# A change to a kernel

A Trainium2 kernel in Tile. Each change is traced through the code before it is run; then its result is given, and at the end why.

## The inputs

From the reference program:

~~~python
D_MODEL = 1024
BATCH = 1
SEQ = 1024
DEPTH = 1
DEC_BATCH = 8
DEC_SEQ = 4
PAST_LEN = 4096
PAGE_SIZE = 128
HEAD_DIM = 128
SWA_GROUPS = ((128, 1), (512, 4), (2048, 16))
N_SWA = 3
SWA_HEADS = 4
SWA_BAND = 128
GLA_HEADS = 4
GLA_DK = 64
GLA_DV = 128
GLA_RANK = 16
GLA_TAU = 16.0
GLA_CHUNK = 64
MEM_LEN = 256
MEM_HEADS = 4
BRANCH_W = 512
N_BRANCH = 3
D_FF = 2816
ROPE_THETA = 10000.0
EPS = 1e-6
NEG = -1e30
SPLIT_SIZES = (3 * N_SWA * SWA_HEADS * HEAD_DIM,
               GLA_HEADS * GLA_DK,
               GLA_HEADS * GLA_DK,
               GLA_HEADS * GLA_DV,
               GLA_HEADS * GLA_DV,
               GLA_RANK,
               MEM_HEADS * HEAD_DIM)
SPLIT_POINTS = tuple(sum(SPLIT_SIZES[:i + 1]) for i in range(len(SPLIT_SIZES) - 1))
D_IN = sum(SPLIT_SIZES)
kernel_name = 'hybrid_dilated_gla_memory_decode_step'
~~~

The reference program's inputs, by name, type and shape:

~~~text
x_prompt: float32 [1, 1024, 1024]
x_sample: float32 [8, 4, 1024]
mem_prompt: float32 [1, 256, 1024]
cache_swa0: float32 [1, 8, 128, 2, 4, 128]
cache_swa1: float32 [1, 8, 512, 2, 4, 128]
cache_swa2: float32 [1, 8, 2048, 2, 4, 128]
cache_mem_kv: float32 [1, 8, 256, 2, 4, 128]
state_gla: float32 [1, 8, 4, 64, 128]
g_ffn1: float32 [1, 1024]
w_ffn1_in: float32 [1, 1024, 5632]
w_ffn1_out: float32 [1, 2816, 1024]
g_mix: float32 [1, 1024]
w_in: float32 [1, 1024, 6672]
w_gla_a2: float32 [1, 16, 256]
b_gla_a: float32 [1, 256]
g_gla_out: float32 [1, 128]
w_gate: float32 [1, 1024, 3072]
w_branch: float32 [1, 3, 512, 1024]
w_out: float32 [1, 1024, 1024]
g_mem: float32 [1, 1024]
w_mem_kv: float32 [1, 1024, 1024]
g_ffn2: float32 [1, 1024]
w_ffn2_in: float32 [1, 1024, 5632]
w_ffn2_out: float32 [1, 2816, 1024]
g_final: float32 [1024]
~~~

## The kernel

This version passes the check below. Parts that the changes do not touch are left out, as marked.

~~~python
import math
from collections import deque
from contextlib import ExitStack
import numpy as np
import concourse.bass as bass
import concourse.tile as tile
from concourse import mybir
from concourse.masks import make_identity
F32 = mybir.dt.float32
F32R = mybir.dt.float32r
U8 = mybir.dt.uint8
I32 = mybir.dt.int32
# ... lines 13 to 17 left out
D = 1024
KD = D // 128
# ... lines 20 to 23 left out
T = SEQ + NS
NC = 3
C = T // NC
DFF = 2816
NF = DFF // 128
E = 128
H = 4
G = 3
DK = 64
CH = 64
NB = SEQ // 128
# ... lines 35 to 38 left out
DIL = (1, 4, 16)
RES = (1, 4, 8)
COL_Q, COL_K, COL_V = 0, G * H * E, 2 * G * H * E
COL_GQ = 3 * G * H * E
COL_GK = COL_GQ + H * DK
COL_GV = COL_GK + H * DK
COL_GR = COL_GV + H * E
COL_GA = COL_GR + H * E
# ... lines 47 to 53 stand in the diff
def cs(c, nch=NC):
    return slice(c * (T // nch), (c + 1) * (T // nch))
def pieces(n):
    return ((0, 0, 128), (128, 0, 128), (n - 128, 384 - n, 128))
class Core:
    def __init__(self, tc, ctx, A, O):
        self.tc, self.nc, self.A, self.O = tc, tc.nc, A, O
        nc = self.nc
        self.cp = ctx.enter_context(tc.tile_pool(name="consts", bufs=1))
        self.wp = ctx.enter_context(tc.tile_pool(name="weights", bufs=2))
        self.tp = ctx.enter_context(tc.tile_pool(name="temps", bufs=2))
        self.sp = ctx.enter_context(tc.tile_pool(name="slabs", bufs=NSLAB))
        self.pp = ctx.enter_context(tc.tile_pool(name="psum", bufs=4, space=PSUM))
        self.dp = ctx.enter_context(tc.tile_pool(name="scratch", bufs=1, space=DRAM))
# ... lines 68 to 78 left out
        self.streams = [deque() for _ in QUOTA]
        self.later = deque()
    def tick(self):
        for q, s in zip(QUOTA, self.streams):
            for _ in range(q):
                while s:
# ... lines 85 to 89 left out
    def step(self):
        while self.later:
            try:
                next(self.later[0])
                return
            except StopIteration:
                self.later.popleft()
    def finish(self):
        while self.later:
            self.step()
    def flush(self):
        while any(self.streams):
            self.tick()
    def gains(self, names):
        nc = self.nc
        n = sum(self.A[x].shape[1] // 128 for x in names)
        rows = self.cp.tile([n, 128], F32, name="gain_rows")
        cols = self.cp.tile([128, n], F32, name="gain_cols")
        out, i = [], 0
        for x in names:
            m = self.A[x].shape[1] // 128
            nc.scalar.dma_start(rows[i:i + m], self.A[x].rearrange("o (k p) -> (o k) p", p=128))
            out.append(cols[:, i:i + m])
            i += m
        ps = self.aux()[:, :n]
        nc.tensor.transpose(ps, rows, self.ident[:n, :n])
        nc.vector.tensor_copy(cols, ps)
        return out
    def const(self, name, shape, dt=F32):
        t = self.cp.tile(list(shape), dt, name=name)
        self.nc.sync.dma_start(t, self.A[name])
        return t
    def slab(self, name, dt=F32):
        return self.sp.tile([128, T], dt, tag="s", bufs=NSLAB, name=name)
    def t352(self, name):
        return self.tp.tile([128, C], F32, tag="t352", bufs=7, name=name)
    def t264(self, name):
        return self.tp.tile([128, HC], F32, tag="t352", bufs=7, name=name)
# ... lines 128 to 131 left out
    def acc(self):
        return self.pp.tile([128, 512], F32, tag="acc", bufs=4, name="acc")
    def aux(self):
        return self.pp.tile([128, 512], F32, tag="aux", bufs=4, name="aux")
    def raw_weights(self, src, kt, cols):
        raw = self.wp.tile([128, 1024], F32, tag="raw", bufs=WBUFS[0], name="raw")
        self.nc.sync.dma_start(raw[:, :kt * cols].rearrange("p (k c) -> p k c", k=kt), src)
        return raw
    def weights(self, src, kt, cols, slabs=False, raw=None):
        nc = self.nc
        n = kt * cols
        raw = raw or self.raw_weights(src, kt, cols)
        if slabs:
            hi, lo = self.slab("swh", F32R), self.slab("swl", F32R)
        else:
            hi = self.wp.tile([128, 1024], F32R, tag="whi", bufs=WBUFS[1], name="whi")
            lo = self.wp.tile([128, 1024], F32R, tag="wlo", bufs=WBUFS[2], name="wlo")
        nc.scalar.copy(hi[:, :n], raw[:, :n])
        nc.vector.tensor_sub(lo[:, :n], raw[:, :n], hi[:, :n].bitcast(F32))
        hv = hi[:, :n].rearrange("p (k c) -> p k c", k=kt)
        lv = lo[:, :n].rearrange("p (k c) -> p k c", k=kt)
        return [hv[:, i] for i in range(kt)], [lv[:, i] for i in range(kt)]
    def product(self, ps, w, x, first=True, last=True, more=False):
        (wh, wl), (xh, xl) = w, x
        n = len(wh)
        mm = self.nc.tensor.matmul
        for k in range(n):
            mm(ps, wh[k], xh[k], start=first and k == 0, stop=False, skip_group_check=more)
            mm(ps, wh[k], xl[k], start=False, stop=False, skip_group_check=more)
            mm(ps, wl[k], xh[k], start=False, stop=last and k == n - 1, skip_group_check=more)
    def split(self, hi, lo, x, lo_eng=None):
        self.nc.scalar.copy(hi, x)
        (lo_eng or self.nc.gpsimd).tensor_sub(lo, x, hi.bitcast(F32))
# ... lines 165 to 175 left out
    def squares(self, ssq, hv, first):
        nc = self.nc
        if first:
            nc.scalar.activation(ssq, hv, AF.Square)
        else:
            sq = self.tp.tile([128, C], F32, tag="sq", bufs=2, name="sq")[:, :hv.shape[1]]
            nc.scalar.activation(sq, hv, AF.Square)
            nc.gpsimd.tensor_add(ssq, ssq, sq)
    def new_ssq(self, n=C):
        return self.tp.tile([128, C], F32, tag="ssq", bufs=2, name="ssq")[:, :n]
    def rsqrt(self, ssq):
        nc = self.nc
        n = ssq.shape[1]
        y, t = (self.small(f"rq{i}", n) for i in "yt")
        nc.vector.tensor_scalar(t, ssq, 1.0 / D, EPS, op0=ALU.mult, op1=ALU.add)
        nc.gpsimd.tensor_tensor(y, t, self.half.to_broadcast([128, n]), op=ALU.pow)
        return y
    def token_ssq(self, ssq):
        ps = self.aux()[:, :3]
        for i, (t, _, _) in enumerate(pieces(ssq.shape[1])):
            self.nc.tensor.matmul(ps[:, i:i + 1], ssq[:, t:t + 128], self.ones, start=True, stop=True)
        return ps
    def spread(self, parts):
        ps = self.aux()
        at = 0
# ... lines 201 to 206 left out
    def normed(self, h, c, r, g, x):
        nc = self.nc
        for k in range(KD):
            xn = self.t512("xn")[:, :C]
            nc.vector.scalar_tensor_tensor(xn, h[k][:, cs(c)], g[:, k:k + 1], r, op0=ALU.mult, op1=ALU.mult)
            self.split(x[0][k][:, cs(c)], x[1][k][:, cs(c)], xn, nc.vector if k % 2 else nc.gpsimd)
    def norm_steps(self, ssq, then):
        yield
        yield
        yield
        with self.tc.high_priority():
            y = self.rsqrt(self.token_ssq(ssq))
        yield
        yield
        yield
        with self.tc.high_priority():
            r = self.spread([(y[:, i:i + 1], a, b) for i, (_, a, b) in enumerate(pieces(ssq.shape[1]))])
        then(r)
    def pair(self, name, n=KD):
        hi = [self.slab(f"{name}h{i}", F32R) for i in range(n)]
        lo = [self.slab(f"{name}l{i}", F32R) for i in range(n)]
        return hi, lo
def norm_after(k, h, g, x):
    def start(c):
        ssq = k.new_ssq()
        def feature(n):
            k.squares(ssq, h[n][:, cs(c)], n == 0)
            if n == KD - 1:
                if not x:
                    x.append(k.pair("x"))
                k.later.append(k.norm_steps(ssq, lambda r: k.normed(h, c, r, g, x[0])))
        return feature
    return start
def chunk(x, c, nch=NC):
    return [v[:, cs(c, nch)] for v in x[0]], [v[:, cs(c, nch)] for v in x[1]]
class Forms:
    def __init__(self, k):
        self.k = k
        self.three = [[None] * KH, [None] * KH]
        self.last = [[None] * (KH // 2), [None] * (KH // 2)]
        self.normed = [None] * 4
        self.column = {}
    def chunk(self, c, h, r, g, in_place):
# ... lines 250 to 262 stand in the diff
                if i % 2 == 0:
                    self.last[p][i // 2] = k.slab("xs3", F32R)
                js = 5, 6
            else:
                self.three[p][i] = [k.slab("xs0", F32R)]
                js = 0, 1
            for j, kk in zip(js, (i, i + KH)):
                k.split(*self.at(p, i, j), x[kk], nc.gpsimd if kk < KH else nc.vector)
        self.normed[c] = x
    def at(self, p, i, j):
        if j == 6:
            two = self.last[p][i // 2][:, i % 2 * 2 * HC:(i % 2 + 1) * 2 * HC]
            return two[:, :HC], two[:, HC:]
        t = self.three[p][i][{0: 0, 1: 0, 4: 1, 5: 1, 2: 2, 3: 2}[j]]
        n = j % 2 * HC
        return t[:, n:n + HC], t[:, 2 * HC + n:3 * HC + n]
    def sums(self, p):
        k, nc = self.k, self.k.nc
        first, x = self.normed[2 * p:2 * p + 2]
        n = 2 * HC
        for i in range(KH):
            x11, x21, x12, x22 = first[i], first[i + KH], x[i], x[i + KH]
            a = k.slab("xt")
            t2, t1, t3, t4 = (a[:, j * HC:(j + 1) * HC] for j in range(4))
            nc.gpsimd.tensor_sub(t1, x12, x11)
            nc.gpsimd.tensor_sub(t3, x22, x12)
            nc.vector.tensor_sub(t2, x22, t1)
            nc.vector.tensor_sub(t4, x21, t2)
            self.three[p][i].append(k.slab("xs1", F32R))
            s = self.three[p][i][1:]
            k.split(s[1][:, :n], s[1][:, n:], a[:, :n], nc.vector)
            k.split(s[0][:, :n], s[0][:, n:], a[:, n:], nc.gpsimd)
            yield
        self.normed[2 * p:2 * p + 2] = None, None
    def plain(self, c):
        p, js = c // 2, (5, 6) if c % 2 else (0, 1)
        return [[self.at(p, i, j)[part] for j in js for i in range(KH)] for part in range(2)]
    def form(self, p, j):
        return [[self.at(p, i, j)[part] for i in range(KH)] for part in range(2)]
def weight_forms(k, a, b):
    nc = k.nc
    n = KH * 128
    a1, a2, b1, b2 = a[:, :n], a[:, n:2 * n], b[:, :n], b[:, n:2 * n]
    s1, s2, s3, s4 = (k.t512(f"ws{i}") for i in range(1, 5))
    nc.gpsimd.tensor_add(s1, b1, b2)
    nc.gpsimd.tensor_sub(s2, s1, a1)
    nc.gpsimd.tensor_sub(s3, a1, b1)
    nc.gpsimd.tensor_sub(s4, a2, s2)
    out = []
    for i, x in enumerate((a1, a2, s2, s1, s3, b2, s4)):
        if i in (0, 2):
            t = k.wp.tile([128, 1024], F32R, tag="whi", bufs=WBUFS[1], name="whi")
        elif i in (1, 3):
            t = k.wp.tile([128, 1024], F32R, tag="wlo", bufs=WBUFS[2], name="wlo")
        else:
            t = k.slab("swf", F32R)
        k.split(t[:, :n], t[:, n:2 * n], x, nc.vector)
        out.append([[t[:, o + j * 128:o + (j + 1) * 128] for j in range(KH)] for o in (0, n)])
    return out
def pair_products(k, w, x, done, apart=False):
    nc = k.nc
    one, three = [None, None], [None, None]
    keep = [{}, {}]
    def copy(p, name):
        t = keep[p][name] = k.t264(name)
        nc.scalar.copy(t, one[p])
    for n in range(14):
        j, p = (n % 7, n // 7) if apart else (n // 2, n % 2)
        if apart and n in (0, 7):
            while x.normed[2 * p] is not None and k.later:
                k.step()
        if j == 0:
            one[p] = k.acc()[:, :HC]
        if j == 3:
            three[p] = k.acc()[:, :HC]
        ps = k.aux()[:, :HC] if j == 1 else three[p] if j in (3, 6) else one[p]
        k.product(ps, w[j], x.form(p, j), first=j in (0, 1, 3), more=j in (2, 4, 5, 6))
        if j == 0:
            copy(p, "p1")
        elif j == 1:
            done("a1", p, ps, keep[p]["p1"])
        elif j == 2:
            copy(p, "u2")
        elif j == 4:
            copy(p, "u3")
            done("b2", p, three[p], keep[p]["u3"])
        elif j == 5:
            done("b1", p, ps, None)
# ... lines 351 to 374 stand in the diff
    for i in which:
        n = 128 if i < NB else NS
        xt = k.slab("xt")[:n, :D]
        src = k.A["x_prompt"][0, i * 128:(i + 1) * 128] if i < NB else k.A["x_sample"].rearrange("b t d -> (b t) d")
# ... lines 379 to 385 stand in the diff
    nc.gpsimd.memset(sq, 0.0)
    for i in at:
        xt, n, c = rows[i], rows[i].shape[0], i - at[0]
        half = xt[:, :512]
        nc.scalar.activation(k.t512("xjunk")[:n], half, AF.Square, accum_out=sq[:n, c:c + 1])
        half = xt[:, 512:]
        nc.vector.tensor_tensor_reduce(k.t512("xjunk")[:n], half, half, 1.0, 0.0, ALU.mult, ALU.add,
                                       sq[:n, 5 + c:6 + c])
    sq2 = k.small("xsq2", 5)
    with k.tc.high_priority():
        nc.vector.tensor_add(sq2, sq[:, 0:5], sq[:, 5:10])
        y = k.rsqrt(sq2)
    for i in at:
        x.column[i] = y[:rows[i].shape[0], i - at[0]:i - at[0] + 1]
    for at0, at1 in ((0, 4), (4, 5)) if p == 0 else ((5, 8), (8, 9)):
        for f in range(KD):
            ps = k.aux() if f % 2 else k.acc()
            w = 0
            for i in range(at0, at1):
# ... lines 405 to 415 stand in the diff
        t0, t1 = c * HC, (c + 1) * HC
# ... lines 417 to 424 stand in the diff
        k.nc.sync.dma_start(xt[i], k.A["mem_prompt"][0, i * 128:(i + 1) * 128])
    return xt
def mem_kv(k, xt, g, ktd, vd):
    nc, A = k.nc, k.A
    out = k.O["mem_kv_prompt"][0, 0]
    for _ in range(8):
        yield
    ms = k.small("mms", 4)
# ... lines 433 to 441 left out
    for _ in range(4):
# ... lines 443 to 445 left out
    for f in range(0, KD, 2):
        ps = k.aux().rearrange("p (k t) -> p k t", k=2)
        for j in range(2):
            for i in range(2):
                nc.tensor.transpose(ps[:, j, i * 128:(i + 1) * 128], xt[i][:, (f + j) * 128:(f + j + 1) * 128], k.ident)
        xn = k.t512("mxn").rearrange("p (k t) -> p k t", k=2)
        for j in range(2):
            nc.vector.tensor_scalar(xn[:, j], ps[:, j], g[:, f + j:f + j + 1], None, op0=ALU.mult)
        k.split(hi[f // 4][:, f % 4:f % 4 + 2], lo[f // 4][:, f % 4:f % 4 + 2], xn, nc.vector)
        yield
    xh = [hi[f // 4][:, f % 4] for f in range(KD)]
    xl = [lo[f // 4][:, f % 4] for f in range(KD)]
# ... lines 458 to 464 stand in the diff
        kt = k.t352("mkt")[:, :MEM]
        nc.scalar.copy(kt, ps)
        nc.sync.dma_start(ktd[h * E:(h + 1) * E], kt)
        yield
        pt = k.aux()
        for i in range(2):
            nc.tensor.transpose(pt[:, i * 128:(i + 1) * 128], kt[:, i * 128:(i + 1) * 128], k.ident)
        for i in range(2):
            nc.vector.tensor_copy(ktok[i][:, h * E:(h + 1) * E], pt[:, i * 128:(i + 1) * 128])
    for i in range(2):
# ... lines 475 to 481 stand in the diff
            k.product(pv[i], ([x[:, t] for x in xh[f:f + 2]], [x[:, t] for x in xl[f:f + 2]]), (wh, wl),
                      first=f == 0, last=f == KD - 2)
    for i in range(2):
        v = k.t512("mv")
        nc.scalar.copy(v, pv[i])
        nc.sync.dma_start(vd[i * 128:(i + 1) * 128], v)
        nc.sync.dma_start(out[i * 128:(i + 1) * 128, 1].rearrange("t h e -> t (h e)"), v)
def norm_forms_after(k, h, g, x, hd):
    def start(c):
        ssq = k.new_ssq(HC)
        def feature(n):
            hv = h[n][:, cs(c, 4)]
            with k.tc.high_priority():
# ... lines 495 to 501 stand in the diff
    nc = k.nc
    nk = len(kidx)
    sub = ([x[0][i] for i in kidx], [x[1][i] for i in kidx])
    def evac(ps, n, c):
        hv = h[n][:, cs(c, nch)]
        nc.vector.scalar_tensor_tensor(hv, ps, scale, hv, op0=ALU.mult, op1=ALU.add)
    if after_chunk is None:
        for n in range(KD):
            w = k.weights(wview[:, kidx[0]:kidx[0] + nk, n * 128:(n + 1) * 128], nk, 128)
            for c in range(NC):
                ps = k.acc()[:, :T // nch]
                k.product(ps, w, chunk(sub, c, nch))
                evac(ps, n, c)
                k.step()
        return
    ws = [k.weights(wview[:, i:i + 1, :], 1, D, slabs=j < 2) for j, i in enumerate(kidx)]
    told = deque()
    for c in range(nch):
        after = after_chunk(c)
        for n in range(KD):
            ps = k.acc()[:, :T // nch]
            col = slice(n * 128, (n + 1) * 128)
            k.product(ps, ([w[0][0][:, col] for w in ws], [w[1][0][:, col] for w in ws]), chunk(sub, c, nch))
            evac(ps, n, c)
            told.append((after, n))
            if len(told) > lag:
                f, m = told.popleft()
                f(m)
            k.step()
    for f, m in told:
        f(m)
def ffn_view(w_in, j):
    wi = w_in.rearrange("(k p) f -> p k f", p=128)
    return [wi[:, :, o + j * 128:o + (j + 1) * 128] for o in (0, DFF)]
def ffn(k, x, w_in, w_out, hd, h, after_chunk, first=None, filler=None, lag=0):
# ... lines 537 to 549 stand in the diff
                nc.sync.dma_start(hidd[j * 128:(j + 1) * 128, cs(2 * p + c, 4)], t)
            if add is not None:
                nc.vector.tensor_add(add, ps, add)
            if what[0] == "a":
                nc.scalar.activation(add, add, AF.Silu)
                silu[p][what] = add
            if what == "b2":
                second[p] = add
            elif what == "b1":
                s = silu[p]["a1"]
                nc.vector.tensor_mul(s, ps, s)
                store(s, 0)
# ... lines 562 to 580 stand in the diff
        if b < len(blocks) - 1:
            out_product(k, hid, blk, wo, h, 0.5)
        else:
            k.finish()
            out_product(k, hid, blk, wo, h, 0.5, after_chunk=after_chunk, lag=lag)
class Mix:
    def __init__(self, k, u, od, ktd, vd, g_gla):
        self.gv = g_gla
        self.k, self.nc, self.u, self.od, self.ktd, self.vd = k, k.nc, u, od, ktd, vd
        self.wi = k.A["w_in"][0].rearrange("(k p) f -> p k f", p=128)
    def proj(self, *parts):
        k = self.k
        ws = [k.weights(self.wi[:, :, col:col + n], KD, n, slabs=i > 0) for i, (col, n, _) in enumerate(parts)]
        for c in range(NC):
            for w, (col, n, evac) in zip(ws, parts):
                k.tick()
                ps = k.acc()[:n, :C]
                k.product(ps, w, chunk(self.u, c))
                evac(ps, c)
    def copy_to(self, s):
        return lambda ps, c: self.nc.scalar.copy(s[:, cs(c)], ps)
# ... lines 602 to 605 left out
    def gla_begin(self):
# ... lines 607 to 614 left out
        self.a2 = k.cp.tile([65, H * DK], F32, name="a2")
# ... lines 616 to 621 left out
        raw = k.raw_weights(self.wi[:, :, COL_GA:COL_GA + 16], KD, 16)
        rv = raw[:, :KD * 16].rearrange("p (k c) -> p k c", k=KD)
        ghl = k.wp.tile([128, 1024], F32R, tag="whi", bufs=WBUFS[1], name="whi")
        gw = ghl[:, :KD * 64].rearrange("p (k c) -> p k c", k=KD)
        nc.gpsimd.memset(ghl[:, :KD * 64].bitcast(F32), 0.0)
        nc.scalar.copy(gw[:, :, :16], rv)
        nc.vector.tensor_sub(gw[:, :, 32:48], rv, gw[:, :, :16].bitcast(F32))
        qk = [k.slab("gq"), k.slab("gk"), k.slab("gvt")]
        ws = [k.weights(self.wi[:, :, col:col + 128], KD, 128, slabs=i > 0)
              for i, col in enumerate((COL_GQ, COL_GK, COL_GV))]
        for c in range(NC):
            ps = k.acc()[:64, :C]
            x = [v for pair in zip(*chunk(self.u, c)) for v in pair]
            for i, v in enumerate(x):
                nc.tensor.matmul(ps, gw[:, i // 2], v, start=i == 0, stop=i == 2 * KD - 1)
            nc.scalar.copy(ga[:64, cs(c)], ps)
            k.step()
            for w, t in zip(ws, qk):
                ps = k.acc()[:, :C]
                k.product(ps, w, chunk(self.u, c))
                self.copy_to(t)(ps, c)
                k.step()
# ... lines 644 to 646 left out
    def log_alpha(self, dst, ps):
        nc = self.nc
        p, n = dst.shape
# ... lines 650 to 653 left out
        nc.vector.scalar_tensor_tensor(dst, ps, 0.0, t, op0=ALU.min, op1=ALU.subtract)
    def gla_proj(self, hp, qk=None):
        q, kk, *v = qk or [self.proj_copy(col + hp * 128, 128, "gqk") for col in (COL_GQ, COL_GK)]
        v += [self.proj_copy(COL_GV + (2 * hp + i) * E, E, "gvt") for i in range(len(v), 2)]
        return q, kk, v
    def gla(self, hp, q, kk, v, on):
# ... lines 660 to 675 left out
        ps = k.aux()[:NS, :128]
# ... lines 677 to 682 left out
        def decays(ps, cols, t):
# ... lines 684 to 693 left out
            nc.gpsimd.tensor_mul(ke[:, cols], kk[:, cols], ke[:, cols])
            nc.vector.tensor_mul(kd[:, cols], kk[:, cols], kd[:, cols])
# ... lines 696 to 703 left out
        ps = k.aux()[:, :NS]
        nc.tensor.matmul(ps, la_s, self.tri_s, start=True, stop=True)
# ... lines 706 to 712 left out
        def to_tokens(dst, src, quad):
            ps = k.aux()
            for j in range(4):
                i = quad * 4 + j
                nc.tensor.transpose(ps[:, j * 128:(j + 1) * 128], src[:, i * 128:(i + 1) * 128], k.ident)
            nc.scalar.copy(dst[:, quads[quad]], ps)
# ... lines 719 to 728 left out
        for c8 in range(2):
            ps2 = [k.aux(), k.aux()]
            for j in range(4):
                tt = slice((c8 * 4 + j) * 128, (c8 * 4 + j + 1) * 128)
                for half in range(2):
                    rows = slice(half * 64, half * 64 + 64)
                    for i in range(2):
                        f = slice(tt.start + i * 64, tt.start + (i + 1) * 64)
                        nc.tensor.matmul(ps2[half][i * 64:(i + 1) * 64, j * 128:(j + 1) * 128], kdt[rows, f],
                                         vt[i][rows, tt], start=True, stop=True)
# ... lines 739 to 750 left out
        def square(o):
# ... lines 752 to 756 left out
            two = k.slab("osqs", F32R)
            hi, lo = two[:, :n], two[:, 512:512 + n]
            k.split(hi, lo, sq)
# ... lines 760 to 803 left out
        ps = k.aux()[:NS, :384]
# ... lines 805 to 808 left out
        nc.scalar.copy(tok, ps)
# ... lines 810 to 813 left out
        for i in range(2):
# ... lines 815 to 820 left out
            atts.append(att)
# ... lines 822 to 835 left out
        for i in range(2):
# ... lines 837 to 842 left out
            os.append((o, square(o)))
# ... lines 844 to 846 left out
    def gla_gate(self, h, on):
        k, nc = self.k, self.nc
        def evac(ps, c):
            s = k.t352("sr")
            nc.scalar.activation(s, ps, AF.Silu)
            nc.vector.tensor_mul(on[:, cs(c)], on[:, cs(c)], s)
        self.proj((COL_GR + h * E, E, evac))
        nc.sync.dma_start(self.od[1][h * E:(h + 1) * E], on)
    def transposed(self, parts, eng):
        k, nc = self.k, self.nc
        ps = k.aux()
# ... lines 858 to 861 left out
        if eng is nc.scalar:
            nc.scalar.copy(pt[:, :n], ps[:, :n])
# ... lines 864 to 866 left out
    def mem_proj(self, h, mqd):
# ... lines 868 to 870 left out
        def sample_queries():
# ... lines 872 to 875 left out
            nc.scalar.copy(t, ps)
            nc.sync.dma_start(self.mqt[h], t)
        k.streams[3].append(sample_queries())
    def mem_head(self, h, mqd):
# ... lines 880 to 882 left out
        nc.sync.dma_start(kv[:, MEM:].rearrange("p (j e) -> p j e", j=2), self.vd.rearrange("(j p) (h e) -> p h j e", p=128, h=H)[:, h])
# ... lines 884 to 888 left out
        k.split(kvh, kvl, kv, nc.vector)
        qs = k.slab("mqs", F32R)
        def queries(t):
            q = qs[:, t % 512 * 2:t % 512 * 2 + 512]
            k.split(q[:, :256], q[:, 256:], qo[:, t:t + 256], nc.vector)
        queries(0)
        yield
        def scores(t):
# ... lines 897 to 905 left out
            p = k.t512("mp").rearrange("p (j m) -> p j m", j=2)
# ... lines 907 to 924 left out
        for i in range(5):
# ... lines 926 to 930 left out
            if pt is not None:
# ... lines 932 to 934 left out
                if i % 2 == 0:
                    half = slice((i // 2 - 1) * 512, (i // 2) * 512)
                    nc.scalar.copy(qo[:, half], po)
                    nc.sync.dma_start(self.od[2][h * E:(h + 1) * E, half], qo[:, half])
                yield
            if i < 4:
# ... lines 941 to 943 left out
                two = k.slab("mpt", F32R)
                pt = two[:, :512], two[:, 512:1024]
                k.split(*pt, ps, nc.vector)
                yield
    def mem_sample(self, h):
# ... lines 949 to 969 left out
        ps = k.aux()[:NS, :MEM]
# ... lines 971 to 976 left out
        nc.scalar.activation(p, ps, AF.Exp, bias=mx[:NS], scale=SCALE, accum_out=l[:NS])
# ... lines 978 to 986 left out
        ps = k.aux()[:, :2 * NS].rearrange("p (m r) -> p m r", m=2)
# ... lines 988 to 1004 left out
        nc.scalar.copy(row, po)
        yield
        o = k.small("mso", NS, 128, 2)
        ps = k.aux()[:, :2 * 128]
# ... lines 1009 to 1029 left out
    def rope(self, g, dst, smp):
        k, nc = self.k, self.nc
        r = RES[g]
        pv = self.permuted(dst, g)
        def evac(ps, c):
            t1, t2 = k.t352("rp1"), k.t352("rp2")
            cos, sin = self.cos[:, cs(c)], self.sin[:, cs(c)]
            nc.vector.tensor_mul(t1, ps, cos)
# ... lines 1038 to 1042 left out
            nc.gpsimd.tensor_add(pv[:, :, m0:m0 + n // r], view(t1), view(t2))
            if n < C:
                nc.gpsimd.tensor_add(smp, t1[:, n:C], t2[:, n:C])
        return evac
    def swa_unit(self, h, g):
        k, nc = self.k, self.nc
        u = (g * H + h) * E
        q, kk, v = k.slab("q"), k.slab("k"), k.slab("v")
        smp = k.tp.tile([128, 2 * NS], F32, tag="smp", bufs=8, name="smp")
        self.proj((COL_Q + u, E, self.rope(g, q, smp[:, 0:NS])))
        self.proj((COL_K + u, E, self.rope(g, kk, smp[:, NS:2 * NS])))
        self.proj((COL_V + u, E, self.copy_to(v)))
        return q, kk, v, smp
    def blocks(self, g):
# ... lines 1057 to 1061 left out
    def swa_unit_attention(self, h, g, head, q, kk, v, smp):
        k, nc = self.k, self.nc
        qp, kp = self.permuted(q, g), self.permuted(kk, g)
# ... lines 1065 to 1069 left out
        blk = self.blocks(g)
        own = self.band[:, 128:] if g < 2 else self.band2
        before = {0: 1, 1: 4, 2: 0}[g]
        P = {}
        def scores(quad):
            pq = k.slab("pq")
            for pr in range(2):
                ps = k.aux()
                two = []
                for j, (col, rr, m, prev) in enumerate(blk[quad * 4 + pr * 2:quad * 4 + pr * 2 + 2]):
# ... lines 1080 to 1084 left out
                    two.append((s, col, prev))
                for s, col, prev in two:
# ... lines 1087 to 1095 left out
        def values_to_tokens(quad):
# ... lines 1097 to 1102 left out
            nc.scalar.copy(vt[:, quad * 512:quad * 512 + 512], ps)
        def transposes(quad):
            ent = []
            for col, rr, m, prev in blk[quad * 4:quad * 4 + 4]:
                if prev:
                    ent.append((col, P[col][:, :128], col - before))
                ent.append((col, P[col][:, -128:] if prev else P[col], col))
            out = []
            for e0 in range(0, len(ent), 4):
                part = ent[e0:e0 + 4]
                pt = self.transposed([p for _, p, _ in part], nc.vector if e0 else nc.scalar)
                out += [(c, pt[i], vb) for i, (c, _, vb) in enumerate(part)]
            return out
        def values(quad, ent):
# ... lines 1117 to 1128 left out
            nc.scalar.copy(ov, pv)
        out = k.O[f"swa{g}_prompt"][0, 0]
        if g == 0:
            rows = lambda kv, i0, n: out[:, kv, h].unsqueeze(1)
            runs = [(7, 1)]
        elif g == 1:
            rows = lambda kv, i0, n: out[:, kv, h].rearrange("(m r) e -> m r e", r=4)
            runs = [(4, 4)]
        else:
            rows = lambda kv, i0, n: out[:, kv, h].rearrange("(m r) e -> m r e", r=8)[:, i0:i0 + n]
# ... lines 1139 to 1142 left out
        def keys_out(i0, n):
# ... lines 1144 to 1147 left out
            nc.scalar.copy(kt, ps[:, :n * 128])
            nc.sync.dma_start(rows(0, i0, n), kt.rearrange("p (i e) -> p i e", e=E))
# ... lines 1150 to 1163 left out
        for i0, n in runs:
            nc.sync.dma_start(rows(1, i0, n), vt3[:, i0:i0 + n])
# ... lines 1166 to 1168 left out
        ps = k.aux()[:NS, :384]
# ... lines 1170 to 1172 left out
        nc.scalar.copy(tok, ps)
# ... lines 1174 to 1180 left out
        k.streams[1].append(self.swa_sample_scores(h, g, head))
        if g == G - 1:
            k.streams[3].append(self.swa_combine(h, head))
# ... lines 1184 to 1186 left out
    def swa_sample_scores(self, h, g, head):
        k, nc = self.k, self.nc
        src = self.sqt[h * G + g]
        def load(b):
            s = k.slab("kq")[:, :2 * DT * E].rearrange("p (x t e) -> p x t e", x=2, t=DT)
            nc.sync.dma_start(s[:, 0], src[b * DT:(b + 1) * DT].partition_broadcast(128))
# ... lines 1193 to 1210 left out
        if g == G - 1:
            k.streams[3].append(self.swa_sample(h, head))
    def swa_sample(self, h, head):
# ... lines 1214 to 1230 left out
        ps = k.aux()[:, :6 * NS]
# ... lines 1232 to 1270 left out
        nc.scalar.copy(row, po)
        yield
        yield
        ps = k.aux()[:, :128]
# ... lines 1275 to 1278 left out
    def swa_combine(self, h, head):
# ... lines 1280 to 1307 left out
        for half in range(2):
# ... lines 1309 to 1311 left out
            for g in range(G):
                cb.append(k.t512("cb"))
# ... lines 1314 to 1321 left out
    def run(self):
        k = self.k
        mqd = k.dp.tile([H * E, T], F32, name="mqd")
        self.mqt = k.dp.tile([H, NS, E], F32, name="mqt")
        self.sqt = k.dp.tile([H * G, NS, E], F32, name="sqt")
        qk = self.gla_begin()
        on = []
        k.streams[0].append(self.gla(0, *self.gla_proj(0, qk), on))
# ... lines 1330 to 1333 left out
        k.streams[0].append(self.gla(1, *z, on))
# ... lines 1335 to 1339 left out
        for h in range(H):
            head = {"sc": k.tp.tile([128, G, NS], F32, tag="ssc", bufs=2, name="ssc")}
            for g in range(G):
                z = self.swa_unit(h, g)
                k.streams[0].append(self.swa_unit_attention(h, g, head, *z))
                if h == 0 and g < 2:
                    self.gla_gate(2 + g, on[2 + g])
                if g == 0:
                    k.streams[2].append(self.mem_head(h, mqd))
                    k.streams[2].append(self.mem_sample(h))
def gated_branches(k, u, od, order):
# ... lines 1351 to 1353 left out
    def load(n, some):
        raw = [k.slab("oraw") for _ in some]
        for r, kk in zip(raw, some):
            nc.sync.dma_start(r, od[n][kk * 128:(kk + 1) * 128])
        return raw
    raw = load(order[0], range(2))
    for i, n in enumerate(order):
        oh, ol = k.pair("o", H)
        raw += load(n, range(2, H))
        for kk in range(H):
            k.split(oh[kk], ol[kk], raw[kk], nc.vector if kk % 2 else nc.gpsimd)
        wb = k.A["w_branch"][0, n].rearrange("(k p) f -> p k f", p=128)
        for t in range(KD):
            if i == 0:
                out[t] = k.slab("merged")
            if t == KD - 2 and i + 1 < len(order):
                if i == 0:
                    k.flush()
                raw = load(order[i + 1], range(2))
            w1 = k.weights(wg[:, :, n * D + t * 128:n * D + (t + 1) * 128], KD, 128)
            w2 = k.weights(wb[:, :, t * 128:(t + 1) * 128], H, 128)
            def gate(c):
                k.tick()
                pg = k.acc()[:, :C]
                k.product(pg, w1, chunk(u, c))
# ... lines 1379 to 1381 left out
            ahead = [gate(c) for c in range(NC)] if t == 0 else None
            for c in range(NC):
                s = ahead[c] if ahead else gate(c)
                pb = k.acc()[:, :C]
                k.product(pb, w2, chunk((oh, ol), c))
                ov = out[t][:, cs(c)]
# ... lines 1388 to 1393 left out
def store_y(k, h, c, g_rows):
    nc = k.nc
    ps = {}
    if c == 0:
        g_rows.append(k.slab("g_rows")[:, :D])
        nc.sync.dma_start(g_rows[0], k.A["g_final"][0].partition_broadcast(128))
    def feature(f):
        half = f // 4
        if f % 4 == 0:
            for i in range(3):
                ps[half, i] = k.aux() if half == 0 or i == 0 else k.acc()
# ... lines 1405 to 1437 left out
    return feature
def build(ctx, tc, A, O, dbg=None, stop=None):
    k = Core(tc, ctx, A, O)
    nc = k.nc
    ktd = k.dp.tile([H * E, MEM], F32, name="ktd")
    vd = k.dp.tile([MEM, H * E], F32, name="vd")
    od = [k.dp.tile([H * E, T], F32, name=f"od{n}") for n in range(3)]
    hd = [k.dp.tile([D, T], F32, name=f"hd{i}") for i in range(3)]
# ... lines 1446 to 1464 stand in the diff
    ffn(k, x, A["w_ffn1_in"][0], A["w_ffn1_out"][0], hd[0], h, after, raw0,
        lambda: mem_kv(k, mem_rows(k), g_mem, ktd, vd))
    store_h(1, h)
    Mix(k, u[0], od, ktd, vd, g_gla).run()
    m = gated_branches(k, u[0], od, (1, 2, 0))
    assert not any(k.streams)
    if stop == 2:
        for n in range(3):
            nc.sync.dma_start(dbg["o"][n], od[n])
# ... lines 1474 to 1490 stand in the diff
    half = E // 2
    inv = (10000.0 ** (-np.arange(half) / half)).astype(np.float32)
    pos = np.concatenate([np.arange(SEQ), np.tile(PAST + np.arange(DT), DB)]).astype(np.float32)
    ang = (inv[:, None] * pos[None, :]).astype(np.float32).astype(np.float64)
    cos, sin = np.cos(ang).astype(np.float32), np.sin(ang).astype(np.float32)
    i = np.arange(128)
    low = np.where(i[None, :] <= i[:, None], 0.0, NEG)
# ... lines 1498 to 1502 left out
    same = b[:, None] == b[None, :]
# ... lines 1504 to 1518 left out
_INS = ["x_prompt", "x_sample", "mem_prompt", "cache_swa0", "cache_swa1", "cache_swa2", "cache_mem_kv", "state_gla",
        "g_ffn1", "w_ffn1_in", "w_ffn1_out", "g_mix", "w_in", "w_gla_a2", "b_gla_a", "g_gla_out", "w_gate", "w_branch",
        "w_out", "g_mem", "w_mem_kv", "g_ffn2", "w_ffn2_in", "w_ffn2_out", "g_final"]
_OUTS = [("y_prompt", (1, SEQ, D)), ("y_sample", (DB, DT, D)),
         ("swa0_prompt", (1, 1, 128, 2, H, E)), ("swa1_prompt", (1, 1, 512, 2, H, E)),
         ("swa2_prompt", (1, 1, 1024, 2, H, E)), ("mem_kv_prompt", (1, 1, MEM, 2, H, E)),
         ("gla_prompt", (1, 1, H, DK, E)), ("swa0_sample", (1, DB, DT, 2, H, E)),
         ("swa1_sample", (1, DB, DT, 2, H, E)), ("swa2_sample", (1, DB, DT, 2, H, E)),
         ("gla_sample", (1, DB, H, DK, E))]
# ... lines 1528 to 1532 left out
def kernel(**inputs):
    import concourse.bacc as bacc
    from concourse.bass_utils import run_bass_kernel_spmd
    arrays = host_arrays(inputs)
    nc = bacc.Bacc("TRN2", target_bir_lowering=False, num_devices=1)
    A = {n[3:]: nc.dram_tensor(n, a.shape, mybir.dt.from_np(a.dtype), kind="ExternalInput").ap()
# ... lines 1539 to 1545 left out
    return tuple(r.results[0][f"out_{n}"] for n, _ in _OUTS)
~~~

## The check

Each version is built for the chip and then run in the instruction-level simulator with its race detector on. The run must end, and the outputs must be finite and agree with the reference within bounds. A version can fail by a data race, a semaphore race, a deadlock, NaN or inf, wrong values, a read of memory that it has not written, or a refusal by the build. The simulator fills memory that was never written with NaN and refuses most reads of bytes that still belong to an earlier tile. Tile gives a tile its slot at its first write; tiles of one tag take their slots in the order in which the code first writes them, while other ready work may be reordered; a deadlock over slots is found when the kernel is built. The race detector takes semaphore waits and drains, with what follows from them, as order. Queue order serves between TensorE's matmuls and transposes, except in the row-tile case below; on another engine it does not order a compute instruction's write after an earlier compute instruction's read, whatever the distance. It also counts as data races, when nothing orders them, two engines on one PSUM bank and 32-partition quadrant, reads included; two matmuls from different row tiles of one tiling mode into one bank and quadrant; and two Pool instructions in which different Q7 cores both read or both write the same 16 partitions, the cores being counted from each operand's start partition. A wait on an engine's compute instruction covers its earlier compute instructions. Most reads of SBUF or PSUM bytes last written under another tensor's name are refused, padding included.

## Change 1, to the kernel above

~~~diff
--- before.py
+++ after.py
@@ -47,7 +47,8 @@
 COL_MQ = COL_GA + 16
 HC = T // 4
 KH = KD // 2
-HID_BLOCKS = (4, 4, 4, 4, 3, 3)
+HID_BLOCKS = (4, 3, 4, 4, 4, 3)
+HID_FIRST = 15
 NSLAB = 34
 QUOTA = (1, 1, 1, 1)
 WBUFS = (2, 2, 2)
@@ -250,13 +251,13 @@
         k, nc = self.k, self.k.nc
         p, second = c // 2, c % 2
         if in_place:
-            x = [h[kk][:, cs(c, 4)] for kk in range(KD)]
+            x = h
         else:
             two = [k.slab("xn"), k.slab("xn")]
             x = [two[kk % KH // 2][:, (kk % 2 * 2 + kk // KH) * HC:(kk % 2 * 2 + kk // KH + 1) * HC] for kk in range(KD)]
         for i in range(KH):
             for kk in (i, i + KH):
-                nc.vector.scalar_tensor_tensor(x[kk], h[kk][:, cs(c, 4)], g[:, kk:kk + 1], r,
+                nc.vector.scalar_tensor_tensor(x[kk], h[kk], g[:, kk:kk + 1], r,
                                                op0=ALU.mult, op1=ALU.mult)
             if second:
                 self.three[p][i].append(k.slab("xs2", F32R))
@@ -351,24 +352,29 @@
         elif j == 6:
             done("a2", p, ps, keep[p]["u2"])
         k.step()
-def plain_products(k, ws, x, store):
+def plain_products(k, weights, x, store):
     nc = k.nc
-    silu = {}
-    for i, c in ((0, 0), (1, 0), (0, 1), (1, 1), (0, 2), (0, 3), (1, 2), (1, 3)):
-        while x.normed[c] is None and k.later:
-            k.step()
-        ps = k.acc()[:, :HC]
-        k.product(ps, ws[i], x.plain(c))
-        if i == 0:
-            silu[c] = k.t264("silu")
-            nc.scalar.activation(silu[c], ps, AF.Silu)
-        else:
-            nc.vector.tensor_mul(silu[c], ps, silu[c])
-            store(silu[c], c)
-        if (i, c) in ((1, 1), (1, 3)):
-            k.later.append(x.sums(c // 2))
-        k.step()
-        k.step()
+    ws, silu = {}, {}
+    for p in range(2):
+        for u in range(2):
+            for c in (2 * p, 2 * p + 1):
+                while x.normed[c] is None and k.later:
+                    k.step()
+                for i in range(2):
+                    if p == 0 and c == 0:
+                        ws[u, i] = weights(u, i)
+                    ps = k.acc()[:, :HC]
+                    k.product(ps, ws[u, i], x.plain(c))
+                    if i == 0:
+                        s = k.t264("silu")
+                        nc.scalar.activation(s, ps, AF.Silu)
+                    else:
+                        nc.vector.tensor_mul(s, ps, s)
+                        store(u, s, c)
+                    k.step()
+                    if p == 0:
+                        k.step()
+        k.later.append(x.sums(p))
 def x_rows(k, which):
     nc = k.nc
     out = []
@@ -379,7 +385,7 @@
         nc.sync.dma_start(xt, src)
         out.append(xt)
     return out
-def x_features(k, rows, h, g, x, p):
+def x_features(k, rows, h, g, x, p, hd):
     nc = k.nc
     at = range(0, 5) if p == 0 else range(5, NB + 1)
     sq = k.small("xsq", 10)
@@ -405,11 +411,15 @@
                 n = rows[i].shape[0]
                 nc.tensor.transpose(ps[:, w:w + n], rows[i][:, f * 128:(f + 1) * 128], k.ident[:n, :n])
                 w += n
-            dst = h[f][:, at0 * 128:at0 * 128 + w]
-            if f % 2:
-                nc.vector.tensor_copy(dst, ps[:, :w])
-            else:
-                nc.scalar.copy(dst, ps[:, :w])
+            t0, t1 = at0 * 128, at0 * 128 + w
+            for q in range(2):
+                a, b = max(t0, 2 * q * HC), min(t1, 2 * (q + 1) * HC)
+                if a < b:
+                    dst, src = h[q][f][:, a - 2 * q * HC:b - 2 * q * HC], ps[:, a - t0:b - t0]
+                    if f % 2:
+                        nc.vector.tensor_copy(dst, src)
+                    else:
+                        nc.scalar.copy(dst, src)
             if f % 4 == 3:
                 yield
     for c in (2 * p, 2 * p + 1):
@@ -417,8 +427,10 @@
         with k.tc.high_priority():
             r = k.spread([(x.column[i], max(t0 - i * 128, 0), min(t1 - i * 128, rows[i].shape[0]))
                           for i in range(t0 // 128, (t1 - 1) // 128 + 1)])
-        x.chunk(c, h, r, g, False)
-        yield
+        x.chunk(c, [v[:, c % 2 * HC:(c % 2 + 1) * HC] for v in h[p]], r, g, False)
+        yield
+    for f in range(KD):
+        nc.sync.dma_start(hd[f * 128:(f + 1) * 128, cs(p, 2)], h[p][f])
 def mem_rows(k):
     xt = [k.slab("mem")[:, :D] for i in range(2)]
     for i in range(2):
@@ -458,7 +470,8 @@
     wv = A["w_mem_kv"][0].rearrange("(k p) c -> p k c", p=128)
     ktok = [k.slab(f"mktok{i}") for i in range(2)]
     for h in range(H):
-        w = k.weights(wv[:, :, h * E:(h + 1) * E], KD, E)
+        w = k.weights(wv[:, :, h * E:(h + 1) * E], KD, E, slabs=True)
+        yield
         yield
         ps = k.acc()[:, :MEM]
         k.product(ps, w, (xh, xl))
@@ -475,7 +488,8 @@
         nc.sync.dma_start(out[i * 128:(i + 1) * 128, 0].rearrange("t h e -> t (h e)"), ktok[i][:, :H * E])
     pv = [k.acc(), k.acc()]
     for f in range(0, KD, 2):
-        wh, wl = k.weights(wv[:, f:f + 2, H * E:], 2, H * E)
+        wh, wl = k.weights(wv[:, f:f + 2, H * E:], 2, H * E, slabs=True)
+        yield
         yield
         for i in range(2):
             t = slice(i * 128, (i + 1) * 128)
@@ -495,7 +509,7 @@
                 k.nc.sync.dma_start(hd[n * 128:(n + 1) * 128, cs(c, 4)], hv)
             k.squares(ssq, hv, n == 0)
             if n == KD - 1:
-                k.later.append(k.norm_steps(ssq, lambda r: x.chunk(c, h, r, g, True)))
+                k.later.append(k.norm_steps(ssq, lambda r: x.chunk(c, [v[:, cs(c, 4)] for v in h], r, g, True)))
         return feature
     return start
 def out_product(k, x, kidx, wview, h, scale, after_chunk=None, nch=NC, lag=0):
@@ -537,13 +551,17 @@
     nc = k.nc
     wo = w_out.rearrange("(k p) f -> p k f", p=128)
     hidd = k.dp.tile([DFF, T], F32, tag="hidd", bufs=2, name="hidd")
+    def plain_weights(u, i):
+        return k.weights(ffn_view(w_in, u)[i], KD, 128, slabs=u == (1 if first else 0),
+                         raw=first[i] if first and u == 0 else None)
+    plain_products(k, plain_weights, x,
+                   lambda u, t, c: nc.sync.dma_start(hidd[u * 128:(u + 1) * 128, cs(c, 4)], t))
     for j in range(NF):
-        raw = first if first and j == 0 else [k.raw_weights(v, KD, 128) for v in ffn_view(w_in, j)]
-        if j == 0:
-            plain_products(k, [k.weights(None, KD, 128, raw=r) for r in raw], x,
-                           lambda t, c: nc.sync.dma_start(hidd[:128, cs(c, 4)], t))
+        if j < 2:
             continue
-        w = weight_forms(k, *raw)
+        if j == 2:
+            k.step()
+        w = weight_forms(k, *[k.raw_weights(v, KD, 128) for v in ffn_view(w_in, j)])
         silu, second = [{}, {}], [None, None]
         def done(what, p, ps, add):
             def store(t, c):
@@ -562,19 +580,23 @@
             elif what == "a2":
                 nc.gpsimd.tensor_mul(add, second[p], add)
                 store(add, 1)
-        pair_products(k, w, x, done, j == 1)
+        pair_products(k, w, x, done, j == 2)
     k.finish()
-    blocks = [list(range(sum(HID_BLOCKS[:i]), sum(HID_BLOCKS[:i + 1]))) for i in range(len(HID_BLOCKS))]
+    tiles = list(range(HID_FIRST, NF)) + list(range(HID_FIRST))
+    blocks = [tiles[sum(HID_BLOCKS[:i]):sum(HID_BLOCKS[:i + 1])] for i in range(len(HID_BLOCKS))]
     h += [k.slab(f"h{i}") for i in range(KD)]
     for b, blk in enumerate(blocks):
         hid = ({}, {})
         for j in blk:
             raw = k.slab("hraw")
+            if b == 0 and j == blk[0]:
+                first_raw = raw
             nc.sync.dma_start(raw, hidd[j * 128:(j + 1) * 128])
             hid[0][j], hid[1][j] = k.slab("hh", F32R), k.slab("hl", F32R)
             k.split(hid[0][j], hid[1][j], raw, nc.vector if j % 2 else nc.gpsimd)
         if b == 0:
             for i in range(KD):
+                nc.gpsimd.tensor_copy(h[i][:1, :1], first_raw[:1, :1])
                 nc.sync.dma_start(h[i], hd[i * 128:(i + 1) * 128])
         if b == 0 and filler:
             k.later.append(filler())
@@ -1446,19 +1468,16 @@
     def store_h(n, h):
         for i in range(KD):
             nc.sync.dma_start(hd[n][i * 128:(i + 1) * 128], h[i])
-    h = [k.slab(f"x{i}") for i in range(KD)]
+    two = [[k.slab("x") for _ in range(KH)] for _ in range(2)]
+    h0 = [[two[p][f // 2][:, f % 2 * 2 * HC:(f % 2 + 1) * 2 * HC] for f in range(KD)] for p in range(2)]
     rows = x_rows(k, range(5))
     raw0 = [k.raw_weights(v, KD, 128) for v in ffn_view(A["w_ffn1_in"][0], 0)]
     rows += x_rows(k, range(5, NB + 1))
     g_ffn1, g_mix, g_ffn2, g_mem, g_gla = k.gains(("g_ffn1", "g_mix", "g_ffn2", "g_mem", "g_gla_out"))
     x = Forms(k)
-    for _ in x_features(k, rows, h, g_ffn1, x, 0):
+    for _ in x_features(k, rows, h0, g_ffn1, x, 0, hd[0]):
         pass
-    def second():
-        yield from x_features(k, rows, h0, g_ffn1, x, 1)
-        store_h(0, h0)
-    h0 = h
-    k.later.append(second())
+    k.later.append(x_features(k, rows, h0, g_ffn1, x, 1, hd[0]))
     u, h = [], []
     def after(c):
         return norm_after(k, h, g_mix, u)(c)
@@ -1474,17 +1493,29 @@
         for i in range(KD):
             nc.sync.dma_start(dbg["m"][i * 128:(i + 1) * 128], m[i])
         return
-    mp = k.pair("m")
-    for c in range(NC):
+    mp = [[k.slab("mp", F32R) for i in range(KD)] for _ in range(2)]
+    n = 2 * HC
+    for p in range(2):
         for i in range(KD):
-            k.split(mp[0][i][:, cs(c)], mp[1][i][:, cs(c)], m[i][:, cs(c)])
+            k.split(mp[p][i][:, :n], mp[p][i][:, n:], m[i][:, cs(p, 2)], nc.vector if i % 2 else nc.gpsimd)
     h2 = [k.slab(f"r{i}") for i in range(KD)]
     for i in range(KD):
         nc.sync.dma_start(h2[i], hd[1][i * 128:(i + 1) * 128])
     wo = A["w_out"][0].rearrange("(k p) f -> p k f", p=128)
-    out_product(k, mp, list(range(KD - 3)), wo, h2, 1.0)
     x2 = Forms(k)
-    out_product(k, mp, [KD - 3, KD - 2, KD - 1], wo, h2, 1.0, after_chunk=norm_forms_after(k, h2, g_ffn2, x2, hd[2]), nch=4)
+    norm = norm_forms_after(k, h2, g_ffn2, x2, hd[2])
+    for p in range(2):
+        after = [norm(2 * p + c) for c in range(2)]
+        for f in range(KD):
+            w = k.weights(wo[:, :, f * 128:(f + 1) * 128], KD, 128)
+            for c in range(2):
+                ps = k.acc()[:, :HC]
+                k.product(ps, w, ([v[:, c * HC:(c + 1) * HC] for v in mp[p]],
+                                  [v[:, n + c * HC:n + (c + 1) * HC] for v in mp[p]]))
+                hv = h2[f][:, cs(2 * p + c, 4)]
+                nc.vector.tensor_add(hv, ps, hv)
+                after[c](f)
+                k.step()
     g_rows, h3 = [], []
     ffn(k, x2, A["w_ffn2_in"][0], A["w_ffn2_out"][0], hd[2], h3, lambda c: store_y(k, h3, c, g_rows), lag=2)
 def shape_constants():
~~~

### Trace

1. The hunks, in order.
- Constants: `HID_BLOCKS` reordered, `HID_FIRST = 15` added.
- `Forms.chunk` takes sliced `h`.
- `plain_products` covers two hidden tiles u = 0, 1, with `weights` called inside and `sums(p)` appended after both.
- `x_features` writes two half lists `h[q][f]` (528 columns each) and stores each half to `hd`.
- `mem_kv` weights move to slabs (tag "s", 34 slots), with one extra yield each.
- `norm_forms_after` passes slices.
- `ffn`: plain tiles 0 and 1, Winograd-style tiles from 2, rotated block list, a one-element Pool copy into each `h[i]`.
- `build`: x halves in 8 slabs; `mp` per half; the output product as one pass over K, with two chunks per half.

2. Constants. 4+3+4+4+4+3 = 22 = NF. `tiles` is 15..21 followed by 0..14. Blocks are 15-18, 19-21, 0-3, 4-7, 8-11, 12-14. Without `after_chunk`, `out_product` reads `kidx[0]:kidx[0] + nk`, so each block but the last must be contiguous; none crosses the 21-to-0 seam, because 4+3 = 7 = 22-15. The last block still has three tiles, matching `slabs=j < 2`.

3. `x_features` indices. T = 1056, HC = 264. For p=0, rows 0-3: t0=0, t1=512, only q=0, columns 0:512. Row 4: 512..640 gives q=0 columns 512:528 from ps 0:16, and q=1 columns 0:112 from ps 16:128. For p=1: 640..1024 goes to h[1] 112:496; 1024..1056 goes to 496:528. All 528 columns of each half are therefore written. Chunks 0 and 1 read h[0], complete after p=0; chunks 2 and 3 read h[1], complete after p=1. Chunk 2 starts at 528, row 4, whose `x.column[4]` p=0 set. The stores use `cs(p, 2)`, 528 wide, so `hd[0]` is fully written under its own name before `ffn` loads it.

4. Is `hd[0]` stored in time? The p=1 generator has six yields; the seventh step emits the stores. `plain_products` gives two steps per product in p=0, so this happens in u=0, long before the block loop.

5. `plain_products`, data. `plain(1)` reads forms 5 and 6, and `sums(p)` overwrites form 5's half of xs2 through `k.split(s[0]...)`. Could a plain product follow that overwrite? `k.later.append(x.sums(p))` stands after both u loops of that p, so every reader is earlier in the code. `store(u, s, c)` fills hidd rows 0..255 over all four chunks; `pair_products` fills tiles 2..21. No hidd row stays unwritten.

6. Slabs in the first ffn. After p=0 of x_features: rows 4, h[1] 4, xn 4, xs0 4, xs3 2, xs2 4 = 22. Its p=1 frees 4 rows and adds 14: 32. The stores free h[1]: 28. The u=1 weights, after eight steps, add 4: 32. `sums(0)`, i=0: xt 33, xs1 34, xt released, 33. i=1: xt 34; its subtractions are the last readers of two xn slabs (kk%KH//2 = 0 holds kk 0, 1, 4, 5), so 32 before xs1 makes 33. i=2 reaches 34 likewise, and i=3 frees two more. It fits in 34.

7. Slabs in the second ffn. h2 8, forms 10+10, u=0 weights 4 = 32. Here the subtractions free nothing, as x lies in h2. sums(0) i=0: 34, then 33. i=1: xt 34, xs1 would be 35. Does that deadlock? The weight slabs' last readers are the p=1, u=0, c=3 products, two of which follow in the code. Those need `plain(3)`, already written, and acc slots, whose consumers are silu and the multiply; neither needs xs1. So they run while xs1 waits, and release four slabs. This is a delay, and no cycle forms. After that the forms reach 28, and 3 swf at a time as before, 34 with the next set overlapping.

8. Are the sums complete before `pair_products`? p=1 gives eight steps, and sums(0) takes five. `k.step()` at j=2 starts sums(1); `apart` waits at n=7 for `x.normed[2]`. In the second ffn, norm steps for chunks 2 and 3 fall within the 16 steps of p=0, so they precede sums(0).

9. weight buffers. u=0 of the first ffn takes whi and wlo, two each, held until p=1, u=0; nothing in between asks for that tag, since u=1 takes slabs. In the second ffn the roles swap. `raw0` matches `raw=first[i]` for u=0 only; u=1 loads its own.

10. The ssq tag, bufs=2. `norm(2)` and `norm(3)` first write ssq at p=1, f=0, yet chunk 0's `token_ssq` is emitted at the fourth step (p=1, f=0) and chunk 1's at the tenth (f=3). So the third tile's first write precedes, in the code, the last read of the first two. Is there a cycle? `token_ssq(0)` needs ssq(0), complete at p=0 f=7, and an aux bank; `token_ssq(1)` likewise. The chain spread and chunk(0) uses aux, small tiles and slabs, none waiting on ssq(2). The squares of chunks 2 and 3 and their `sq` tiles stall, but matmuls, vector adds, weight copies and stores do not read them. The tag is freed by work that can go ahead, so it closes as a stall.

11. `mp` and the product. Each tile holds hi in 0:528 and lo in 528:1056 = T. The operands `v[:, c * HC:(c + 1) * HC]` and `v[:, n + c * HC:...]` match. Weights are 8 by 128 = 1024 columns. Output is 264 fp32, inside one bank. `tensor_add(hv, ps, hv)` has one PSUM input, legal by the Trainium skill's PSUM page. All 8 K tiles enter once, so the sum equals the former two passes. Slabs: m 8, mp 16, h2 8 = 32; mp[0] is freed before chunk(1)'s forms.

12. The Pool copy. `h[i][:1, :1]` gets `first_raw`, a written F32 slab, in SBUF; it starts at partition 0 like every other Pool operand there. The load of `h[i]` then overwrites it, a write-after-write on one tile that Tile orders. Block 0 asks for 12 + 8 slabs.

13. `mem_kv`: h 8, a block 12, mem 2, mktok 2 and weights 2, plus the hi/lo tiles whose allocation is left out; with four for those, 30. `n = 1024` fits 1056. It ends before the last product, whose 8+6+4+16 = 34 is then undisturbed.

14. Forecast: no fault stands. The riskiest new access is the third ssq first write ahead of `token_ssq`; it closes because `y = self.rsqrt(self.token_ssq(ssq))` needs only the already finished ssq. The 35th slab of step 7 comes next, closed by the remaining u=0 products. Residual doubt lies with left-out lines and slot scheduling. The version is expected to pass.

Verdict before the run: it passes the check (chance of passing: 80 in 100).

### Result

The version deadlocked.

~~~text
DeadlockException: Deadlock detected!
Tile xt_23213 (needed by I-23214, InstTensorTensor from kernel.py::288) is waiting for a slot of tag 's' of pool 'slabs' (bufs=34); all of that tag's slots are held by r1_21427, r2_21428, r3_21429, r5_21431, r6_21432, r7_21433, swf_23189, swf_23192, swf_23195, xs0_22148, xs0_22155, xs0_22162, xs0_22169, xs0_22684, xs0_22691, xs0_22698, xs0_22705, xs1_22931, xs1_22968, xs1_23005, xs1_23042, xs1_23160, xs2_22386, xs2_22394, xs2_22401, xs2_22409, xs2_22817, xs2_22825, xs2_22832, xs2_22840, xs3_22387, xs3_22402, xs3_22818, xs3_22833.
Tile whi_23450 (needed by I-23451, InstTensorCopy from kernel.py::164) is waiting for a slot of tag 'whi' (without tag= or offset=, a tile's tag is its name) of pool 'weights' (bufs=2); all of that tag's slots are held by whi_23183, whi_23444.
Tile wlo_23453 (needed by I-23454, InstTensorCopy from kernel.py::164) is waiting for a slot of tag 'wlo' (without tag= or offset=, a tile's tag is its name) of pool 'weights' (bufs=2); all of that tag's slots are held by wlo_23186, wlo_23447.
Tile raw_23671 (needed by I-23672, InstDMACopy from kernel.py::139) is waiting for a slot of tag 'raw' (without tag= or offset=, a tile's tag is its name) of pool 'weights' (bufs=2); all of that tag's slots are held by raw_23434, raw_23669.
If the tiles on a line above must be live at the same time, raise bufs= for their tag or give some of them another tag.
  line 1572, in kernel: with tile.TileContext(nc, schedule_with_timeline_sim=True) as tc:
~~~

## Trying a fix

`xt_23213` is the scratch slab of `sums(1)`, i=1, in the second `ffn`. The 34 holders are six `r`, eight `xs0`, five `xs1`, eight `xs2`, four `xs3` and three `swf`. Before `sums(1)` 32 are live; i=0 adds one `xs1` and frees `r0` and `r4`, leaving 31. The change's single `k.step()` at `j == 2` emits only i=0, so `weight_forms` fills the pool with three `swf`. Their last readers are the p=1 products, which need the rest of `sums(1)`: a cycle, the `whi`, `wlo` and `raw` waits standing behind it. The old loop stepped twice after appending those sums. A repair must emit i=1 before the `swf` writes, freeing `r1` and `r5`; the step before `weight_forms` is the place. The first `ffn` has only four `xn` slabs there and fits.

~~~diff
--- before.py
+++ after.py
@@ -561,4 +561,5 @@
             continue
         if j == 2:
+            k.step()
             k.step()
         w = weight_forms(k, *[k.raw_weights(v, KD, 128) for v in ffn_view(w_in, j)])
~~~

After i=1 the count is 24 forms, two new `xs1` and four `r`, 30; three `swf` make 33. The i=2 `xt` takes the 34th slot, and its subtractions free `r2` and `r6` before `xs1` asks. i=3 stays lower. Later tiles hold 28 forms plus two sets of three `swf`, 34. The step adds no tile and changes no operand. The remaining risk is a fault later in the second `ffn` or in left-out lines of `store_y`. Chance of passing: 83 in 100.

The patched version passed the check.

The run confirms that the cycle is gone and that no second fault hid behind it in the simulator; the patched version was not run on a chip. The patch cures the fault for the check and keeps every hunk. It gives up the choice to emit i=1 between the first pair products. "A repair must emit i=1 before the `swf` writes" is too strong: one slot freed elsewhere would also serve. Draining `k.later` there would by the same count also serve; neither was run.

## Why change 1 failed

A tile's first write waits for a slot, and first writes of one tag keep the order of the code. A stall ends only if some holder's last access can run without the waiting tile. The slot at the first write and the order come from the check's text, the holders from the message.

Before the change the second of the two steps freed two more h2 slabs ahead of the first `weight_forms`.

On a chip. The build stops while the instructions are being ordered, so no program exists and nothing reaches a chip.

The trace in hindsight. Step 7 went wrong. It counted `sums(0)` in the second ffn and then wrote "After that the forms reach 28, and 3 swf at a time as before, 34 with the next set overlapping". That assumes the eight h2 slabs are gone and all forms exist before any `swf`. Step 8 printed the contrary, "`k.step()` at j=2 starts sums(1)", without a slot sum for that moment.

"as before" also hid the protection: the earlier loop's two `k.step()` calls after `k.later.append(x.sums(c // 2))`, of which the change kept one.

Step 14's "no fault stands" fell with this. The 35th slab that step 7 did meet, in `sums(0)`, closes as it said; the patched version, which leaves that part alone, passed.

To carry over. When a change moves where a generator is queued or how many `k.step()` calls precede the next allocations of its tag, recount the tag's slots at that point for each caller, above all the one whose inputs still occupy slots of that tag.
